# A change to a kernel

A Trainium2 kernel in raw Bass. Each change is traced through the code before it is run; then its result is given, and at the end why.

## The inputs

From the reference program:

~~~python
D_MODEL = 1024
BATCH = 1
SEQ = 512
DEPTH = 1
CHUNK = 64
Q_BLOCK = 128
HEAD_DIM = 64
N_HEADS_SPARSE = 8
N_HEADS_SB = 8
W_SPARSE = N_HEADS_SPARSE * HEAD_DIM
W_SB = N_HEADS_SB * HEAD_DIM
N_IDX_HEADS = 8
IDX_DIM = 64
INDEX_TOPK = 256
N_BUCKETS = 32
MAX_DISTANCE = 128
D_FF = -(-8 * D_MODEL // (3 * 256)) * 256
RMS_EPS = 1e-6
IN_SIZES = (W_SPARSE, W_SPARSE, W_SPARSE,
            N_IDX_HEADS * IDX_DIM, IDX_DIM, N_IDX_HEADS,
            W_SB, W_SB, W_SB,
            D_MODEL, D_MODEL)
IN_WIDTH = sum(IN_SIZES)
kernel_name = 'hybrid_dsa_stickbreaking_block'
_drawn_inputs = setup_inputs
def setup_inputs(seed: int = 0) -> dict:
    key = jax.random.key(seed)
    ks = jax.random.split(key, 16)
    f32 = jnp.float32
    def w(k, shape, fan_in):
        return jax.random.normal(k, shape, f32) * fan_in ** -0.5
    def gain(k):
        return 1.0 + 0.05 * jax.random.normal(k, (DEPTH, D_MODEL), f32)
    return {
        'x': jax.random.normal(ks[0], (BATCH, SEQ, D_MODEL), f32),
        'w_in': w(ks[1], (DEPTH, D_MODEL, IN_WIDTH), D_MODEL),
        'w_branch_sparse': w(ks[2], (DEPTH, W_SPARSE, D_MODEL), W_SPARSE),
        'w_branch_sb': w(ks[3], (DEPTH, W_SB, D_MODEL), W_SB),
        'w_out': w(ks[4], (DEPTH, D_MODEL, D_MODEL), D_MODEL),
        'w_gate_up': w(ks[5], (DEPTH, D_MODEL, 2 * D_FF), D_MODEL),
        'w_down': w(ks[6], (DEPTH, D_FF, D_MODEL), D_FF),
        'g_pre_mix': gain(ks[7]),
        'g_post_mix': gain(ks[8]),
        'g_pre_ffn': gain(ks[9]),
        'g_post_ffn': gain(ks[10]),
        'rel_bias': 0.5 * jax.random.normal(ks[11], (N_BUCKETS, N_HEADS_SPARSE), f32),
    }
def setup_inputs(seed=0):
    import zlib
    import numpy as np
    out = dict(_drawn_inputs(seed))
    spreads = {}
    factors = {}
    for name, (base, spread) in spreads.items():
        noise = np.random.default_rng([zlib.crc32(name.encode()), seed]).standard_normal(out[name].shape)
        drawn = base * np.exp(spread * noise) if base else spread * noise
        out[name] = __import__('jax').numpy.asarray(drawn.astype(out[name].dtype))
    for name, factor in factors.items():
        out[name] = (out[name] * factor).astype(out[name].dtype)
    return out
~~~

## The kernel

This version passes the check below. Parts that the changes do not touch are left out, as marked.

~~~python
import math
from contextlib import ExitStack
import numpy as np
import concourse.bass as bass
from concourse import mybir
F32 = mybir.dt.float32
F32R = mybir.dt.float32r
ACT = mybir.ActivationFunctionType
ALU = mybir.AluOpType
P = 128
D, S = 1024, 512
KC = D // P
TB = S // P
HD = 64
HEADS = 8
PAIRS = HEADS // 2
CHUNK = 64
TOPK = min(256, S // 4)
FF = -(-8 * D // (3 * 256)) * 256
# ... lines 20 to 25 stand in the diff
COL_QB = COL_KI + HD + HEADS
COL_KB, COL_VB = COL_QB + W, COL_QB + 2 * W
COL_GA = COL_QB + 3 * W
COL_GB = COL_GA + D
KW = HD + HEADS
# ... lines 31 to 36 left out
T_GA = T_QKA + 2 * PAIRS
T_GB = T_GA + KC
# ... lines 39 to 45 stand in the diff
ALL = 2 * HEADS
FILL = T_BR - T_FILL
GATES = T_GA - T_FILL
READ = PAIRS + 2
LAST = 4
# ... lines 51 to 57 left out
SHARE = 256
def fill_range(i, part):
    first = FIRST_FILL + i * sum(STEPS) + sum(STEPS[:part])
# ... lines 61 to 63 left out
def t5_bucket(rel):
    half = BUCKETS // 2
# ... lines 66 to 81 left out
def build(nc, first, gain_cols, first_kw, x, w_in, w_branch_sparse, w_branch_sb, w_out, w_gate_up, w_down,
          g_pre_mix, g_post_mix, g_pre_ffn, g_post_ffn, rel_bias, out):
    ctx = ExitStack()
    def sem(name):
        return ctx.enter_context(nc.semaphore(name))
    top = [0]
    def sb(name, cols, dt=F32, rows=P):
        shape = [rows] + (list(cols) if isinstance(cols, (list, tuple)) else [cols])
        t = nc.alloc_sbuf_tensor_at(name, shape, dt, offset=base + top[0])
        top[0] += -(-int(np.prod(shape[1:])) * 4 // 32) * 32
        return t
    base = -(-nc.sbuf_base // 512) * 512
    h_hi, h_lo = sb("h_hi", [KC, S], F32R), sb("h_lo", [KC, S], F32R)
    raw = sb("raw", [4, 1024])
    w_hi_at = top[0]
    w_hi, w_lo = sb("w_hi", [2, 1024], F32R), sb("w_lo", [2, 1024], F32R)
    ident = sb("ident", P)
    rel_in_rows = sb("rel_in_rows", HEADS, rows=BUCKETS)
    sumsq, var, std, rstd = (sb(n, 4 * TB + 1) for n in ("sumsq", "var", "std", "rstd"))
# ... lines 101 to 104 left out
    rel_far = sb("rel_far", 1, rows=HEADS)
    g_cols = sb("g_cols", KC)
    eps = sb("eps", 1)
    top[0] = zone1 = -(-top[0] // 512) * 512
# ... lines 109 to 113 left out
    zone2 = top[0]
# ... lines 115 to 123 left out
    end = top[0]
    top[0] = zone2
# ... lines 126 to 131 left out
    top[0] = zone2
    wi_t = sb("wi_t", S)
    r_row = sb("r_row", S)
    top[0] = ki_at
    x_square = sb("x_square", D)
    top[0] = w_hi_at
    warm, ones = sb("warm", P), sb("ones", P, F32R)
    r_hi, r_lo = sb("r_hi", TB, F32R), sb("r_lo", TB)
    top[0] = w_hi_at + 4 * D
    kw_raw = sb("kw_raw", [KC, KW])
    top[0] = w_hi_at + 4 * 2 * D
    wq_raw = sb("wq_raw", [RING, S])
    assert top[0] <= w_hi_at + 4 * 4 * D
    top[0] = zone2 - 4 * TRI
    kw_hi, kw_lo = sb("kw_hi", [KC, KW], F32R), sb("kw_lo", [KC, KW], F32R)
    assert top[0] <= zone2
    top[0] = zone1
# ... lines 149 to 152 left out
    top[0] = after_xg
    wv_hi, wv_lo = sb("wv_hi", [LAST, 1024], F32R), sb("wv_lo", [LAST, 1024], F32R)
    top[0] = heads_out
    wq_hi, wq_lo = sb("wq_hi", [KC, S], F32R), sb("wq_lo", [KC, S], F32R)
    top[0] = heads_out
    relu_buf = sb("relu_buf", [2, TRI])
    top[0] = heads_out
    keep_buf = sb("keep_buf", TRI)
    top[0] = heads_out + 4 * KC * S
    ends = sb("ends", TRI)
    top[0] = zone1
    wo_hi, wo_lo = sb("wo_hi", [LAST, D], F32R), sb("wo_lo", [LAST, D], F32R)
    wu_hi, wu_lo = sb("wu_hi", [2, D], F32R), sb("wu_lo", [2, D], F32R)
    top[0] = zone1
# ... lines 167 to 181 stand in the diff
    def bank(b, cols=512):
        return ps[:, b, 0:cols]
# ... lines 184 to 190 left out
    f_dram = nc.dram_tensor("f_dram", (HEADS, 384), F32, kind="Internal").ap()
    f_copies = nc.dram_tensor("f_copies", (HEADS, P, 384), F32, kind="Internal").ap()
# ... lines 193 to 204 stand in the diff
        "xg_hi_done", "xg_lo_done", "wq_hi_early_done", "wq_hi_done", "wq_lo_done")
    chunk_done, qi_rest_done = sems("chunk_done", "qi_rest_done")
    g_mix_in, g_ffn_in, g_out_in, wsb_in = sems("g_mix_in", "g_ffn_in", "g_out_in", "wsb_in")
    f_out, stored, toep_in = sem("f_out"), sem("stored"), sems("toep_in0", "toep_in1")
    raw_in, w_hi_done, w_lo_done, tile_done = sems("raw_in", "w_hi_done", "w_lo_done", "tile_done")
# ... lines 210 to 222 stand in the diff
    round_max, round_replaced, mask_done, far_masked = sems("round_max", "round_replaced", "mask_done", "far_masked")
    v_done, va_kept, vb_kept = sems("v_done", "va_kept", "vb_kept")
    qk_hi_done, q_lo_done, k_lo_done = sems("qk_hi_done", "q_lo_done", "k_lo_done")
    v_hi_done, v_lo_done, scores_done = sems("v_hi_done", "v_lo_done", "scores_done")
    out_done, o_hi_done, o_lo_done = sems("out_done", "o_hi_done", "o_lo_done")
    att_rest_done, att_out_done = sems("att_rest_done", "att_out_done")
    ends_done, keep_done, beta_done, scan_done = sems("ends_done", "keep_done", "beta_done", "scan_done")
    a_hi_done, a_lo_done = sems("a_hi_done", "a_lo_done")
    bias_mask_done, logits_done, neg_max_done, exp_done = sems("bias_mask_done", "logits_done", "neg_max_done", "exp_done")
    p_inv_done, probs_done, probs_turned = sems("p_inv_done", "probs_done", "probs_turned")
# ... lines 233 to 238 stand in the diff
    wup = w_gate_up[0].rearrange("(c p) n -> p c n", p=P)
    wbr = [w_branch_sparse[0].rearrange("(c p) n -> p c n", p=P),
           w_branch_sb[0].rearrange("(c p) n -> p c n", p=P)]
    block = ctx.enter_context(nc.Block())
    def at(i, n=1):
        return bass.ds(i, n)
    @block.sync
    def _(sp):
# ... lines 247 to 265 left out
        def pair(d, j, src, first=None):
            if not isinstance(d, int) or d >= 2:
                sp.wait_ge(w_lo_done, (d - 1) * 2)
            if not isinstance(d, int) or d >= 1:
                sp.wait_ge(raw_in, d * 32)
            if first:
                first(d, j)
            for u in range(2):
                dst, s = src(raw[:, at((d % 2) * 2 + u), :], j, u)
                sp.dma_start(dst, s).then_inc(raw_in, 16)
        def cols(w, first, step_j, step_u):
            def src(dst, j, u):
                return dst.rearrange("p o (c n) -> p (o c) n", c=KC), w[:, :, at(first + j * step_j + u * step_u, P)]
            return src
        def loop(first_tile, n, src):
            with sp.Fori(0, n) as j:
                pair(j + first_tile // 2, j, src)
        heads_b = cols(win, COL_QB, P, W)
        pair(T_QKB // 2, 0, heads_b)
        def v_rows(dst, j, u):
            d2 = dst.rearrange("p o (s n) -> p (o s) n", s=2)
            rows = w_in[0][at((2 * j + u) * P, P), :]
# ... lines 288 to 334 left out
        def rows(w):
            def src(dst, j, u):
                return dst.rearrange("p o n -> p (o n)"), w[at((2 * j + u) * P, P), :]
            return src
        for j in range(KC // 2):
            pair(T_OUT // 2 + j, j, rows(w_out[0]))
            if j < 2:
                sp.wait_ge(m_lo_done, 1)
                for t in (2 * j, 2 * j + 1):
                    sp.dma_start(x1[:, t, :], x_rows[:, t, :]).then_inc(x1_in[t], 16)
            if j == 2:
# ... lines 346 to 357 stand in the diff
        for n in range(2):
            sp.wait_ge(y_done[1], 2 + n)
            if n:
                sp.wait_ge(y_done[0], 3)
            half = slice(n * 512, (n + 1) * 512)
# ... lines 363 to 365 left out
    def _(pe):
        mm = nc.tensor.matmul
# ... lines 368 to 370 left out
        def chunk_mms(acc, slot, c, first, last, a_hi_, a_lo_, hi=w_hi, lo=w_lo):
# ... lines 372 to 376 left out
        def proj_part(acc, slot, c0, c1, hi=w_hi, lo=w_lo):
# ... lines 378 to 380 left out
        def proj_blocks(i, t0, t1):
            hi, lo = (w_hi, w_lo) if i < 2 else (wu_hi, wu_lo)
# ... lines 383 to 386 left out
        def token_block(t, slot, act_hi_, act_lo_, first, last, hi=w_hi, lo=w_lo):
# ... lines 388 to 392 left out
        def token_tile(slot, act_hi_, act_lo_, first, last, order=range(TB), before=None, signal=None,
                       hi=w_hi, lo=w_lo):
            for i, t in enumerate(order):
                if before:
                    before(i)
                ins = token_block(t, slot, act_hi_, act_lo_, first, last, hi, lo)
                if signal is not None and i < TB - 1:
                    ins.then_inc(signal, 1)
            return ins
# ... lines 402 to 408 left out
        def block_by_block(end, hi, lo, acts, ready, before=None, lead=LAST, blocks=TB):
# ... lines 410 to 427 left out
        def first_part(tile, u, t0, t1):
            if t0 == 0:
                weights(tile + u)
            pe.wait_ge(h_lo_done, t1)
# ... lines 432 to 438 stand in the diff
            for j in range(PAIRS):
                if first and j == PAIRS // 2:
                    pe.wait_ge(wq_hi_early_done, 1)
                ins = mm(bank(j), w[:, c, j * P:(j + 1) * P], act[:, c, :], start=first, stop=last)
# ... lines 443 to 449 stand in the diff
                mm(bank(7), ones[:, :], diag_lo, start=False, stop=True).then_inc(r_spread, 1)
# ... lines 451 to 468 left out
        for c in range(KC):
            acc = ps[0:KW, 6, :]
# ... lines 471 to 474 left out
        def indexer_scores(h):
# ... lines 476 to 487 left out
            for b in (3, 2, 1):
                n, rows = (b + 1) * P, slice(b * P, (b + 1) * P)
# ... lines 490 to 617 left out
        for c in range(KC // 2):
            pe.wait_ge(m_lo_done, c + 1)
            weights(T_OUT + c)
            token_tile(c % 2, m_hi[:, c, :], m_lo[:, c, :], c == 0, False,
                       order=(0, 2, 1, 3) if c == 0 else range(TB),
                       before=out_banks if c == 0 else None).then_inc(tile_done, 1)
# ... lines 624 to 634 left out
        def up(j):
            for u in range(2):
                for g in range(2):
                    weights(T_UP + 4 * j + 2 * u + g)
# ... lines 639 to 659 stand in the diff
                down(j * 2 + u, u, False)
        block_by_block(T_END, wd_hi, wd_lo, [(h_hi[:, i, :], h_lo[:, i, :]) for i in range(LAST)],
                       lambda i: activations(FC - LAST + i), lead=2, blocks=TB - 1)
        block_in_halves(TB - 1, wd_hi, wd_lo, [(h_hi[:, i, :], h_lo[:, i, :]) for i in range(LAST)])
# ... lines 664 to 674 stand in the diff
        def split_qk(i):
            g, h = i // 2, i % 2
            r = slice(HD * h, HD * h + HD)
# ... lines 678 to 692 left out
        def square(k, t, src, dst):
            run(dst, src, ACT.Square, accum_out=sumsq[:, k * TB + t:k * TB + t + 1]).then_inc(squared[k], 1)
# ... lines 695 to 723 left out
        sc.sem_inc(acc_free, PAIRS)
        sc.wait_ge(g_cols_in, 16)
        round_x(0)
# ... lines 727 to 733 stand in the diff
        for c in range(TB + 1, KC):
            round_x(c)
# ... lines 736 to 756 left out
        def split_value(c):
            hi, _, slot = value_slot(c)
# ... lines 759 to 842 left out
        def gate(slot):
# ... lines 844 to 881 left out
        split(T_OUT // 2 + 1, 1)
        for c in range(KC // 2, KC):
            sc.wait_ge(raw_in, (T_OUT + c) // 2 * 32 + 32)
            sc.wait_ge(m_lo_done, KC)
# ... lines 886 to 897 stand in the diff
        nc.scalar.preload_act_table(ACT.Sqrt)
        def square_out(t):
            square_sum(1, t, T_OUT + KC, 0)
# ... lines 901 to 921 left out
        second_norm(2)
        second_norm(3)
# ... lines 924 to 938 stand in the diff
            run(w_hi[:, u, :], raw[:, (T_UP + u) % 4, :], ACT.Copy).then_inc(w_hi_done, 1)
            if u == 0:
# ... lines 941 to 954 stand in the diff
            c = FC - LAST + i
            sc.wait_ge(raw_in, (T_DOWN + c) // 2 * 32 + 32)
            run(wd_hi[:, i, :], raw[:, (T_DOWN + c) % 4, :], ACT.Copy).then_inc(w_hi_done, 1)
# ... lines 958 to 964 stand in the diff
                sc.wait_ge(block_done, 2 * (TB - 1) + 1)
            else:
                sc.wait_ge(tile_done, T_END - LAST + 1)
            k = 4 * TB - 1 + n
            run(silu[:, n, :], bank(2 * TB - 2 + n), ACT.Square, accum_out=sumsq[:, k:k + 1]).then_inc(squared[3], 1)
        k = 4 * TB - 1
        sc.wait_ge(half_var, 1)
        sc.wait_ge(squared[3], TB + 1)
# ... lines 973 to 979 stand in the diff
        sub = ALU.subtract
        nc.gpsimd.memset(ones[:, :].bitcast(F32), 1.0).then_inc(const, 1)
        nc.gpsimd.memset(ident[:, :], 0.0).then_inc(const_gp, 1)
# ... lines 983 to 991 stand in the diff
            gp.wait_ge(w_lo_done, tiles)
            gp.wait_ge(q_lo_done, i + 2)
            gp.wait_ge(qk_hi_done, 3 * i + 1)
            nc.gpsimd.tensor_tensor(q_lo[r, h, :], proj[r, 2 * g, :], q_twice[r, h, :], sub).then_inc(q_lo_done, 1)
# ... lines 996 to 1031 left out
        def bias_part(first_run, end_run):
            for b, first, last in runs[first_run:end_run]:
                ins = nc.gpsimd.tensor_scalar(f_bias[:, first:last], rel_t[:, b:b + 1].to_broadcast([HEADS, last - first]),
                                              1.0, None, ALU.mult)
            return ins
# ... lines 1037 to 1043 stand in the diff
        gp.wait_ge(wq_lo_done, KC)
        nc.gpsimd.tensor_tensor(kw_lo[:, :, :], kw_raw[:, :, :], kw_hi[:, :, :], sub).then_inc(kw_lo_done, 1)
# ... lines 1046 to 1054 left out
        def split_value(c):
            hi, lo, slot = value_slot(c)
# ... lines 1057 to 1085 left out
        def split_fill(k):
            hi, lo, slot = fill_slot(k)
# ... lines 1088 to 1098 left out
        for i in range(ALL):
            first, end = fill_range(i, 0)
# ... lines 1101 to 1125 left out
        split(T_UP // 2, 0)
        split(T_UP // 2, 1)
        for u in range(2):
            gp.wait_ge(w_hi_done, T_UP + u + 3)
# ... lines 1130 to 1138 stand in the diff
            gp.wait_ge(w_hi_done, t + 1)
# ... lines 1140 to 1149 stand in the diff
        sub = ALU.subtract
        def inverse(k, t):
            i = slice(k * TB + t, k * TB + t + 1)
# ... lines 1153 to 1155 left out
        def scale_rows(k, t, dst, src, gain):
            inverse(k, t)
            stt(dst, src, rstd[:, k * TB + t:k * TB + t + 1], gain, ALU.mult, ALU.mult).then_inc(x_normed, 1)
        def rest_turned(t):
            ve.wait_ge(h_hi_done, t + 1)
# ... lines 1161 to 1168 stand in the diff
            stt(xg_lo[:, c, :], x_t[:, c, :], g_cols[:, c:c + 1], xg_hi[:, c, :], ALU.mult, sub).then_inc(xg_lo_done, 1)
        def make_h(c):
            if c >= 2:
                ve.wait_ge(xh_lo_done, c - 1)
            stt(bank(4 + c % 2), x_t[:, c, :], g_cols[:, c:c + 1], bank(7), ALU.mult, ALU.mult).then_inc(xh_made, 1)
        def rest_h(c):
            ve.wait_ge(xh_hi_done, c + 1)
            tt(h_lo[:, c, :], bank(4 + c % 2), h_hi[:, c, :], sub).then_inc(xh_lo_done, 1)
# ... lines 1177 to 1184 stand in the diff
            tt(qi_lo[:, t, :], bank(t), qi_hi[:, t, :], sub).then_inc(qi_rest_done, 1)
        def round_wq(c):
            ve.wait_ge(wq_in[c], 16)
            half = 0 if c else W // 2
# ... lines 1189 to 1198 left out
        rest_x(TB)
        ve.wait_ge(ident_turned, 1)
# ... lines 1201 to 1213 stand in the diff
        ve.wait_ge(r_spread, 1)
# ... lines 1215 to 1383 left out
        def two_banks(t):
            return ps[:, 2 * t:2 * t + 2, :].rearrange("p b n -> p (b n)")
        def scale_sum(dst, norm, t, gain):
            inverse(norm, t)
            stt(dst, two_banks(t), rstd[:, norm * TB + t:norm * TB + t + 1], gain[:, :],
                ALU.mult, ALU.mult).then_inc(y_normed, 1)
# ... lines 1390 to 1417 left out
        def up(j):
            for u in range(2):
                ve.wait_ge(silu_done, j * 2 + (u + 1))
                ve.wait_ge(tile_done, j * 4 + (T_UP + 2 * u + 2))
                tt(act[:, at(j * 2 + u), :], silu[:, at(u), :], ps[:, 2 * u + 1:2 * u + 2, :], ALU.mult).then_inc(act_done, 1)
        def rest_act(j):
# ... lines 1424 to 1433 stand in the diff
            c = FC - LAST + i
            ve.wait_ge(d_hi_done, c + 1)
# ... lines 1436 to 1445 stand in the diff
        tt(bank(2 * t), bank(2 * t), g_out_row[:, halves[0]], ALU.mult).then_inc(y_normed, 1)
        ts(var[:, i:i + 1], sumsq[:, i:i + 1], 1.0 / D, EPS, ALU.mult, ALU.add).then_inc(half_var, 1)
        ve.wait_ge(squared[3], TB + 1)
        tt(bank(2 * t + 1), bank(2 * t + 1), g_out_row[:, halves[1]], ALU.mult).then_inc(y_normed, 1)
        inverse(3, t)
        ve.wait_ge(y_normed, 2 * TB + 1)
        for n, cols in enumerate((512, 512 - SHARE)):
            if n:
                ve.wait_ge(share_scaled, 1)
            part = slice(n * 512, n * 512 + cols)
# ... lines 1456 to 1459 left out
def kernel(**inputs):
# ... lines 1461 to 1468 left out
    for name, a in laid.items():
        arrays[f"in_{name}"] = np.ascontiguousarray(a)
        args.append(nc.dram_tensor(f"in_{name}", a.shape, F32, kind="ExternalInput").ap())
    for name in _INS:
        a = np.ascontiguousarray(inputs[name])
        arrays[f"in_{name}"] = a
        args.append(nc.dram_tensor(f"in_{name}", a.shape, mybir.dt.from_np(a.dtype), kind="ExternalInput").ap())
    args.append(nc.dram_tensor("out", (1, S, D), F32, kind="ExternalOutput").ap())
    build(nc, *args)
    return run_bass_kernel_spmd(nc, [arrays], core_ids=[0]).results[0]["out"]
~~~

## The check

Each version is built for the chip and then run in the instruction-level simulator with its race detector on. The run must end, and the outputs must be finite and agree with the reference within bounds. A version can fail by a data race, a semaphore race, a deadlock, NaN or inf, wrong values, a read of memory that it has not written, or a refusal by the build. The simulator fills memory that was never written with NaN and refuses most reads of bytes that still belong to an earlier tile.

## Change 1, to the kernel above

~~~diff
--- before.py
+++ after.py
@@ -20,6 +20,9 @@
 FC = FF // P
 EPS = 1e-6
 BUCKETS, MAX_DISTANCE = 32, 128
+HALF = S // 2
+Q = KC // 2 * P
+SEVENS = FC - 4
 W = HEADS * HD
 COL_QA, COL_KA, COL_VA, COL_QI = 0, W, 2 * W, 3 * W
 COL_KI = 4 * W
@@ -39,7 +42,8 @@
 T_BR = T_GB + KC
 T_OUT = T_BR + KC
 T_UP = T_OUT + KC
-T_DOWN = T_UP + 2 * FC
+PLAIN = 4
+T_DOWN = T_UP + 2 * PLAIN
 T_END = T_DOWN + FC
 PACK = {4: 0, 3: 512, 1: 896, 2: 1024}
 TRI = 1280
@@ -167,15 +171,49 @@
     wd_hi, wd_lo = sb("wd_hi", [LAST, D], F32R), sb("wd_lo", [LAST, D], F32R)
     top[0] = zone1
     act = sb("act", [FC, S])
-    d_hi, d_lo = sb("d_hi", [2, S], F32R), sb("d_lo", [2, S], F32R)
-    silu = sb("silu", [2, S])
+    sets_at = top[0]
+    top[0] = sets_at + 4 * 3 * D
     y_buf = sb("y_buf", [TB, D])
-    g_mix_row, g_out_row, g_ffn_row = sb("g_mix_row", D), sb("g_out_row", D), sb("g_ffn_row", D)
+    rows_at = top[0]
+    g_mix_row = sb("g_mix_row", D)
+    top[0] += 4 * D
+    g_ffn_row = sb("g_ffn_row", D)
+    gate_2 = sb("gate_2", HALF)
     assert top[0] <= zone2
     top[0] = zone2
     m_hi, m_lo = sb("m_hi", [KC, S], F32R), sb("m_lo", [KC, S], F32R)
     x1 = sb("x1", [TB, D])
-    top[0] = end = max(end, top[0])
+    silu = sb("silu", [2, S])
+    p1_kept, p5_kept, u2, u3 = (sb(n, HALF) for n in ("p1_kept", "p5_kept", "u2", "u3"))
+    top[0] = sets_at
+    quart_hi, quart_lo = [sb("quart_hi0", 3 * Q, F32R)], [sb("quart_lo0", 3 * Q, F32R)]
+    sum_hi, sum_lo = [sb("sum_hi0", 4 * Q, F32R)], [sb("sum_lo0", 4 * Q, F32R)]
+    assert top[0] <= rows_at
+    top[0] = rows_at
+    quart_hi.append(sb("quart_hi1", 3 * Q, F32R))
+    quart_lo.append(sb("quart_lo1", 3 * Q, F32R))
+    assert top[0] <= zone2 - 4 * HALF
+    top[0] = w_hi_at
+    sum_hi.append(sb("sum_hi1", 4 * Q, F32R))
+    sum_lo.append(sb("sum_lo1", 4 * Q, F32R))
+    sums = []
+    for n in range(2):
+        top[0] = w_hi_at + 4 * 4 * Q if n else rows_at - 4 * 4 * Q
+        sums.append(sb(f"sums{n}", 4 * Q))
+    top[0] = sets_at
+    wn_hi, wn_lo = sb("wn_hi", [2, D], F32R), sb("wn_lo", [2, D], F32R)
+    d_hi, d_lo = sb("d_hi", [2, S], F32R), sb("d_lo", [2, S], F32R)
+    g_out_row = sb("g_out_row", D)
+    assert top[0] <= rows_at
+    top[0] = zone2
+    t_hi, t_lo = sb("t_hi", [4, KC // 2, HALF], F32R), sb("t_lo", [4, KC // 2, HALF], F32R)
+    top[0] = zone2 + 4 * KC * S
+    t_sums = sb("t_sums", [4, KC // 2, HALF])
+    top[0] = zone2
+    y_end = sb("y_end", [TB, D])
+    top[0] = zone1 + 4 * 8 * S
+    early, late = sb("early", [KC, HALF]), sb("late", [KC // 2, HALF])
+    top[0] = end
     f_bias = sb("f_bias", 384, rows=HEADS)
     ps = ctx.enter_context(nc.psum_tensor("ps", [P, 8, 512], F32))
     flat = ps[:, :, :].rearrange("p b n -> p (b n)")
@@ -193,12 +231,12 @@
     def sems(*names):
         return [sem(n) for n in names]
     diag_hi, diag_lo = h_lo[:, KC - 2, :], h_lo[:, KC - 1, :]
-    r_hi_done, r_lo_done = sem("r_hi_done"), sem("r_lo_done")
+    r_done = sem("r_done")
     x_in_got, x1_in = sems(*(f"x_in_got{t}" for t in range(TB))), sems(*(f"x1_in{t}" for t in range(TB)))
     small_in, kw_in, g_cols_in = sems("small_in", "kw_in", "g_cols_in")
     x_t_in, wq_in = sems(*(f"x_t_in{c}" for c in range(KC))), sems(*(f"wq_in{c}" for c in range(KC)))
     qi_twice_in = sems(*(f"qi_twice_in{t}" for t in range(PAIRS)))
-    warm_done, ident_turned, diag_done, r_spread, r_kept = sems("warm_done", "ident_turned", "diag_done", "r_spread", "r_kept")
+    ident_turned, diag_done, r_spread, r_kept = sems("ident_turned", "diag_done", "r_spread", "r_kept")
     wq_part_done = sem("wq_part_done")
     xh_made, xh_hi_done, xh_lo_done, ki_scaled = sems("xh_made", "xh_hi_done", "xh_lo_done", "ki_scaled")
     xg_hi_done, xg_lo_done, wq_hi_early_done, wq_hi_done, wq_lo_done = sems(
@@ -210,13 +248,13 @@
     acc_free = sem("acc_free")
     squared, root_done, inverse_done = (
         sems(*(f"{n}{k}" for k in range(4))) for n in ("squared", "root_done", "inverse_done"))
-    eps_set = sem("eps_set")
+    warm_eps_set = sem("warm_eps_set")
     x_normed, block_turned, h_hi_done, h_lo_done = sems("x_normed", "block_turned", "h_hi_done", "h_lo_done")
     block_done, y_normed, x1_done = sems("block_done", "y_normed", "x1_done")
     share_scaled = sem("share_scaled")
     y_done, half_var = sems("y_done0", "y_done1"), sem("half_var")
     const, const_gp, edges_done = sems("const", "const_gp", "edges_done")
-    small_turned, far_kept, small_kept = sems("small_turned", "far_kept", "small_kept")
+    small_turned, small_kept = sems("small_turned", "small_kept")
     kw_hi_done, kw_lo_done, kw_done, wi_done, w_tok_done = sems("kw_hi_done", "kw_lo_done", "kw_done", "wi_done", "w_tok_done")
     wi_t_done, ki_hi_done, ki_halves_done, qi_hi_done, ki_zeroed = sems("wi_t_done", "ki_hi_done", "ki_halves_done", "qi_hi_done", "ki_zeroed")
     idx_scores, idx_relu, idx_summed = sems("idx_scores", "idx_relu", "idx_summed")
@@ -233,6 +271,10 @@
     sigmoid_done, gated, mixed, summed = sems("sigmoid_done", "gated", "mixed", "summed")
     m_hi_done, m_lo_done = sems("m_hi_done", "m_lo_done")
     silu_done, act_done, d_hi_done, d_lo_done = sems("silu_done", "act_done", "d_hi_done", "d_lo_done")
+    early_made, t_hi_done, t_done = sems("early_made", "t_hi_done", "t_done")
+    up_in, sum_made, parts_hi_done, parts_lo_done, last_lo_done = sems(
+        "up_in", "sum_made", "parts_hi_done", "parts_lo_done", "last_lo_done")
+    product_done, product_kept, summed_up = sems("product_done", "product_kept", "summed_up")
     out_rows = out[0].rearrange("(t p) d -> p t d", p=P)
     x_rows = x[0].rearrange("(t p) d -> p t d", p=P)
     win = w_in[0].rearrange("(c p) n -> p c n", p=P)
@@ -346,12 +388,39 @@
                 sp.wait_ge(m_lo_done, KC)
                 sp.dma_start(g_mix_row[:, :], g_post_mix[0:1, :].partition_broadcast(P)).then_inc(g_mix_in, 16)
                 sp.dma_start(g_ffn_row[:, :], g_pre_ffn[0:1, :].partition_broadcast(P)).then_inc(g_ffn_in, 16)
-        for j in range(2):
+        for j in range(PLAIN):
             pair(T_UP // 2 + j, j, cols(wup, 0, P, FF))
-        sp.dma_start(g_out_row[:, :], g_post_ffn[0:1, :].partition_broadcast(P)).then_inc(g_out_in, 16)
-        with sp.Fori(2, FC) as j:
-            pair(j + T_UP // 2, j, cols(wup, 0, P, FF))
-        loop(T_DOWN, FC // 2, rows(w_down[0]))
+        def quarters(p, v):
+            gate, up_ = (raw[:, 2 * v + u, :].rearrange("p (c n) -> p c n", c=KC) for u in range(2))
+            sp.dma_start(gate, wup[:, :, at(p * P + PLAIN * P, P)]).then_inc(up_in, 16)
+            for k in range(2):
+                half = slice(KC // 2 * (1 - k), KC // 2 * (2 - k))
+                sp.dma_start(up_[:, KC // 2 * k:KC // 2 * k + KC // 2, :],
+                             wup[:, half, at(p * P + (PLAIN * P + FF), P)]).then_inc(up_in, 16)
+        def raw_free(n):
+            sp.wait_ge(sum_made, n * 4)
+            sp.wait_ge(parts_lo_done, n * 3)
+            sp.wait_ge(last_lo_done, n)
+        sp.wait_ge(raw_in, T_DOWN * 16)
+        for p in range(2):
+            sp.wait_ge(w_lo_done, T_DOWN - 2 + 2 * p)
+            if p:
+                sp.wait_ge(up_in, 48)
+            quarters(p, p)
+        with sp.Fori(1, SEVENS // 2) as j:
+            for v in range(2):
+                sp.wait_ge(up_in, j * 96 + 48 * v)
+                raw_free(j * 2 + (v - 1))
+                quarters(j * 2 + v, v)
+        sp.wait_ge(up_in, 48 * SEVENS)
+        for k in range(2):
+            raw_free(SEVENS - 1 + k)
+            pair(T_DOWN // 2 + k, k, rows(w_down[0]))
+            if k == 0:
+                sp.wait_ge(product_done, 7 * (SEVENS - 1))
+                sp.dma_start(g_out_row[:, :], g_post_ffn[0:1, :].partition_broadcast(P)).then_inc(g_out_in, 16)
+        with sp.Fori(2, FC // 2) as j:
+            pair(j + T_DOWN // 2, j, rows(w_down[0]))
         for t in range(TB - 1):
             sp.wait_ge(y_done[t // 2], t % 2 + 1)
             sp.dma_start(out_rows[:, t, :], x1[:, t, :]).then_inc(stored, 16)
@@ -432,7 +501,7 @@
             ins = proj_blocks(u, t0, t1)
             if t1 == TB:
                 ins.then_inc(tile_done, 1)
-        pe.wait_ge(warm_done, 1)
+        pe.wait_ge(warm_eps_set, 1)
         for _ in range(WARM):
             mm(bank(4)[:, 0:P], warm[:, :], warm[:, :], start=True, stop=True)
         def first_pass(w, act, c, first, last):
@@ -443,7 +512,7 @@
             return ins
         for c in range(KC):
             if c == TB + 1:
-                pe.wait_ge(small_kept, 1)
+                pe.wait_ge(small_kept, 2)
                 pe.wait_ge(diag_done, 1)
                 mm(bank(7), ones[:, :], diag_hi, start=True, stop=False)
                 pe.wait_ge(diag_done, 2)
@@ -639,21 +708,66 @@
                     if g == 0:
                         pe.wait_ge(act_done, 2 * j + u + 1)
                     proj_part(bank(2 * u + g), g, 0, KC).then_inc(tile_done, 1)
-        with pe.Fori(1, FC // 2) as j:
-            up(j)
+        up(1)
+        def product(acc, hi, lo, first_col, b_hi, b_lo, first):
+            for c in range(KC // 2):
+                col = slice(first_col + c * P, first_col + (c + 1) * P)
+                mm(acc, hi[:, col], b_hi[:, c, :], start=first and c == 0, stop=False, skip_group_check=True)
+                mm(acc, hi[:, col], b_lo[:, c, :], start=False, stop=False, skip_group_check=True)
+                ins = mm(acc, lo[:, col], b_hi[:, c, :], start=False, stop=c == KC // 2 - 1, skip_group_check=True)
+            return ins
+        def h_quarter(k, t):
+            part = slice(KC // 2 * k, KC // 2 * (k + 1)), slice(HALF * t, HALF * (t + 1))
+            return h_hi[:, part[0], part[1]], h_lo[:, part[0], part[1]]
+        def t_sum(i):
+            return t_hi[:, i, :, :], t_lo[:, i, :, :]
+        def seven(p, v):
+            first_bank = 4 - 4 * v
+            a, b1, c, b2 = (bank(first_bank + n, HALF) for n in range(4))
+            q_hi_, q_lo_, s_hi_, s_lo_ = quart_hi[v], quart_lo[v], sum_hi[v], sum_lo[v]
+            pe.wait_ge(parts_hi_done, p * 3 + 1)
+            pe.wait_ge(parts_lo_done, p * 3 + 1)
+            pe.wait_ge(silu_done, p * 2 + 1)
+            product(a, q_hi_, q_lo_, 0, *h_quarter(0, 0), True).then_inc(product_done, 1)
+            pe.wait_ge(parts_hi_done, p * 3 + 2)
+            pe.wait_ge(parts_lo_done, p * 3 + 2)
+            pe.wait_ge(summed_up, p * 5 + 1)
+            product(b1, s_hi_, s_lo_, Q, *t_sum(2), True).then_inc(product_done, 1)
+            pe.wait_ge(summed_up, p * 5 + 4)
+            product(c, s_hi_, s_lo_, 0, *t_sum(0), True).then_inc(product_done, 1)
+            pe.wait_ge(parts_hi_done, p * 3 + 3)
+            pe.wait_ge(parts_lo_done, p * 3 + 3)
+            pe.wait_ge(summed_up, p * 5 + 5)
+            product(b2, s_hi_, s_lo_, 2 * Q, *t_sum(1), True).then_inc(product_done, 1)
+            pe.wait_ge(product_kept, p * 2 + 1)
+            product(a, q_hi_, q_lo_, Q, *h_quarter(1, 0), False).then_inc(product_done, 1)
+            pe.wait_ge(product_kept, p * 2 + 2)
+            product(c, s_hi_, s_lo_, 3 * Q, *h_quarter(1, 1), False).then_inc(product_done, 1)
+            pe.wait_ge(last_lo_done, p + 1)
+            pe.wait_ge(summed_up, p * 5 + 12)
+            product(b2, q_hi_, q_lo_, 2 * Q, *t_sum(3), False).then_inc(product_done, 1)
+        pe.wait_ge(t_hi_done, 5)
+        pe.wait_ge(t_done, 8)
+        seven(0, 0)
+        pe.wait_ge(act_done, 2 + PLAIN)
+        with pe.Fori(0, SEVENS // 2 - 1) as j:
+            for v in (1, 0):
+                seven(j * 2 + (2 - v), v)
+        seven(SEVENS - 1, 1)
         def activations(c):
             pe.wait_ge(d_hi_done, c + 1)
             pe.wait_ge(d_lo_done, c + 1)
         def down(c, u, first, order=range(TB), before=None):
             weights(c + T_DOWN)
             activations(c)
-            token_tile(u, d_hi[:, u, :], d_lo[:, u, :], first, False, order=order, before=before).then_inc(tile_done, 1)
+            token_tile(u, d_hi[:, u, :], d_lo[:, u, :], first, False, order=order, before=before,
+                       hi=wn_hi, lo=wn_lo).then_inc(tile_done, 1)
         def down_banks(i):
             if i == 0:
                 pe.wait_ge(act_done, 1 + FC)
-            if i == TB - 1:
+            if i == TB // 2:
                 pe.wait_ge(act_done, 2 + FC)
-        down(0, 0, True, order=(0, 2, 3, 1), before=down_banks)
+        down(0, 0, True, order=(2, 3, 0, 1), before=down_banks)
         down(1, 1, False)
         with pe.Fori(1, (FC - LAST) // 2) as j:
             for u in range(2):
@@ -664,11 +778,11 @@
     @block.scalar
     def _(sc):
         run = nc.scalar.activation
-        def split(d, u):
+        def split(d, u, hi=w_hi):
             sc.wait_ge(raw_in, d * 32 + 32)
             if not isinstance(d, int) or d >= 1:
                 sc.wait_ge(tile_done, d * 2 + (u - 1))
-            run(w_hi[:, at(u), :], raw[:, at((d % 2) * 2 + u), :], ACT.Copy).then_inc(w_hi_done, 1)
+            run(hi[:, at(u), :], raw[:, at((d % 2) * 2 + u), :], ACT.Copy).then_inc(w_hi_done, 1)
         def read_out(t, u, slot, scale):
             sc.wait_ge(tile_done, t + 1)
             run(proj[:, at(slot), :], ps[:, at(u), :], ACT.Copy, scale=scale).then_inc(acc_free, 1)
@@ -727,7 +841,7 @@
         for c in range(1, TB + 1):
             round_x(c)
             square_x(c - 1)
-        sc.wait_ge(eps_set, 1)
+        sc.wait_ge(warm_eps_set, 2)
         sc.wait_ge(ident_turned, 1)
         sc.wait_ge(squared[0], TB)
         run(bank(5)[:, P:P + TB], sumsq[:, 0:TB], ACT.Sqrt, scale=1.0 / D, bias=eps[:, 0:1]).then_inc(root_done[0], 1)
@@ -886,12 +1000,12 @@
             run(wo_hi[:, c - KC // 2, :], raw[:, (T_OUT + c) % 4, :], ACT.Copy).then_inc(w_hi_done, 1)
         def two_banks(t):
             return ps[:, 2 * t:2 * t + 2, :].rearrange("p b n -> p (b n)")
-        def square_sum(k, t, end_tile, blocks):
+        def square_sum(k, t, end_tile, blocks, left=y_buf):
             if t < TB - 1:
                 sc.wait_ge(block_done, blocks + t + 1)
             else:
                 sc.wait_ge(tile_done, end_tile)
-            square(k, t, two_banks(t), y_buf[:, t, :])
+            square(k, t, two_banks(t), left[:, t, :])
         def square_x1(t):
             sc.wait_ge(x1_done, t + 1)
             square(2, t, x1[:, t, :], y_buf[:, t, :])
@@ -924,15 +1038,10 @@
         round_turned(2)
         nc.scalar.preload_act_table(ACT.Silu)
         round_turned(3)
-        def round_act(c, u):
-            sc.wait_ge(act_done, c + 3)
-            run(d_hi[:, at(u), :], act[:, at(c), :], ACT.Copy).then_inc(d_hi_done, 1)
-        def up(j):
-            for u in range(2):
-                split(j * 2 + (T_UP // 2 + u + 1), 0)
-                sc.wait_ge(act_done, j * 2 + (u + 1))
-                run(silu[:, u, :], bank(2 * u), ACT.Silu).then_inc(silu_done, 1)
-                split(j * 2 + (T_UP // 2 + u + 1), 1)
+        def halves_of(k):
+            return ps[:, 4 + k:7 + k:2, :].rearrange("p t (c n) -> p c t n", n=P)
+        sc.wait_ge(h_lo_done, TB)
+        run(late[:, :, :].rearrange("p c (t n) -> p c t n", n=P), halves_of(0), ACT.Copy).then_inc(t_hi_done, 1)
         sc.wait_ge(raw_in, T_UP // 2 * 32 + 96)
         for u in range(2):
             sc.wait_ge(tile_done, T_UP + u + 1)
@@ -941,14 +1050,68 @@
                 run(silu[:, 0, :], bank(0), ACT.Silu).then_inc(silu_done, 1)
         sc.wait_ge(tile_done, T_UP + 3)
         run(silu[:, 1, :], bank(2), ACT.Silu).then_inc(silu_done, 1)
-        with sc.Fori(1, FC // 2 - 1) as j:
-            up(j)
+        for n in range(2):
+            sc.wait_ge(t_done, 2 * n + 2)
+            for i in (2 * n, 2 * n + 1):
+                run(t_hi[:, i, :, :], t_sums[:, i, :, :], ACT.Copy).then_inc(t_hi_done, 1)
+        def quarters_hi(p, v):
+            sc.wait_ge(up_in, p * 48 + 48)
+            run(quart_hi[v][:, 0:2 * Q], raw[:, 2 * v, :], ACT.Copy)
+            run(quart_hi[v][:, 2 * Q:3 * Q], raw[:, 2 * v + 1, 0:Q], ACT.Copy).then_inc(parts_hi_done, 1)
+        def sums_hi(p, v, n):
+            sc.wait_ge(sum_made, p * 4 + (2 * n + 2))
+            part = slice(2 * Q * n, 2 * Q * (n + 1))
+            run(sum_hi[v][:, part], sums[v][:, part], ACT.Copy).then_inc(parts_hi_done, 1)
+        split(T_UP // 2 + 3, 0)
+        sc.wait_ge(act_done, 3)
+        run(silu[:, 0, :], bank(0), ACT.Silu).then_inc(silu_done, 1)
+        split(T_UP // 2 + 3, 1)
+        quarters_hi(0, 0)
+        sums_hi(0, 0, 0)
+        sums_hi(0, 0, 1)
+        sc.wait_ge(tile_done, T_DOWN - 1)
+        sc.wait_ge(act_done, 4)
+        run(silu[:, 1, :], bank(2), ACT.Silu).then_inc(silu_done, 1)
+        def first_kept(p, v):
+            sc.wait_ge(product_done, p * 7 + 1)
+            run(p1_kept[:, :], bank(4 - 4 * v, HALF), ACT.Copy).then_inc(product_kept, 1)
+        def fifth_kept(p, v):
+            sc.wait_ge(product_done, p * 7 + 3)
+            run(p5_kept[:, :], bank(4 - 4 * v + 2, HALF), ACT.Copy).then_inc(product_kept, 1)
+        def silu_gates(p, v):
+            sc.wait_ge(product_done, p * 7 + 5)
+            sc.wait_ge(act_done, p + (2 + PLAIN))
+            run(silu[:, 0, 0:HALF], bank(4 - 4 * v, HALF), ACT.Silu).then_inc(silu_done, 1)
+            sc.wait_ge(summed_up, p * 5 + 14)
+            run(silu[:, 0, HALF:S], gate_2[:, :], ACT.Silu).then_inc(silu_done, 1)
+        def window(p, v):
+            quarters_hi(p + 1, 1 - v)
+            first_kept(p, v)
+            fifth_kept(p, v)
+            sums_hi(p + 1, 1 - v, 0)
+            sums_hi(p + 1, 1 - v, 1)
+            silu_gates(p, v)
+        sc.wait_ge(tile_done, T_DOWN)
+        window(0, 0)
+        with sc.Fori(0, SEVENS // 2 - 1) as j:
+            for v in (1, 0):
+                sc.wait_ge(product_done, j * 14 + 7 * (2 - v))
+                window(j * 2 + (2 - v), v)
+        def round_act(c, u):
+            sc.wait_ge(act_done, c + 3)
+            run(d_hi[:, at(u), :], act[:, at(c), :], ACT.Copy).then_inc(d_hi_done, 1)
+        p = SEVENS - 1
+        sc.wait_ge(product_done, 7 * p)
+        split(T_DOWN // 2, 0, wn_hi)
+        first_kept(p, 1)
+        split(T_DOWN // 2, 1, wn_hi)
+        fifth_kept(p, 1)
         round_act(0, 0)
         round_act(1, 1)
-        up(FC // 2 - 1)
+        silu_gates(p, 1)
         with sc.Fori(0, (FC - LAST) // 2 - 1) as j:
             for u in range(2):
-                split(j + (T_DOWN // 2 + 1), u)
+                split(j + (T_DOWN // 2 + 1), u, wn_hi)
                 round_act(j * 2 + (u + 2), u)
         sc.wait_ge(d_lo_done, 2 * LAST)
         for i in range(LAST):
@@ -958,7 +1121,7 @@
             run(h_hi[:, i, :], act[:, c, :], ACT.Copy).then_inc(d_hi_done, 1)
         nc.scalar.preload_act_table(ACT.Sqrt)
         for t in range(TB - 1):
-            square_sum(3, t, T_END, TB - 1)
+            square_sum(3, t, T_END, TB - 1, y_end)
             root(3, t)
         for n in range(2):
             if n == 0:
@@ -973,7 +1136,7 @@
         run(std[:, k:k + 1], sumsq[:, k + 1:k + 2], ACT.Sqrt, scale=1.0 / D, bias=var[:, k:k + 1]).then_inc(root_done[3], 1)
         sc.wait_ge(inverse_done[3], TB)
         sc.wait_ge(y_normed, 2 * TB + 1)
-        run(y_buf[:, TB - 1, D - SHARE:D], bank(2 * TB - 1)[:, 512 - SHARE:512], ACT.Copy,
+        run(y_end[:, TB - 1, D - SHARE:D], bank(2 * TB - 1)[:, 512 - SHARE:512], ACT.Copy,
             scale=rstd[:, k:k + 1]).then_inc(share_scaled, 1)
     @block.gpsimd
     def _(gp):
@@ -983,9 +1146,9 @@
         gp.wait_ge(const_gp, 1)
         nc.gpsimd.affine_select(ident[:, :], ident[:, :], pattern=[[-1, P]], base=0, channel_multiplier=1,
                                 compare_op=ALU.not_equal, fill=1.0).then_inc(const, 1)
-        def split(d, u):
+        def split(d, u, hi=w_hi, lo=w_lo):
             gp.wait_ge(w_hi_done, d * 2 + (u + 1))
-            nc.gpsimd.tensor_tensor(w_lo[:, at(u), :], raw[:, at((d % 2) * 2 + u), :], w_hi[:, at(u), :], sub).then_inc(w_lo_done, 1)
+            nc.gpsimd.tensor_tensor(lo[:, at(u), :], raw[:, at((d % 2) * 2 + u), :], hi[:, at(u), :], sub).then_inc(w_lo_done, 1)
         def split_qk(i, tiles):
             g, h = i // 2, i % 2
             r = slice(HD * h, HD * h + HD)
@@ -1037,7 +1200,7 @@
         for c in range(KC):
             rest_wq(c)
             if c == 2:
-                gp.wait_ge(small_kept, 1)
+                gp.wait_ge(small_kept, 2)
             if 2 <= c < KC - 1:
                 bias_part(4 * (c - 2), 4 * (c - 1))
         gp.wait_ge(kw_hi_done, 1)
@@ -1130,9 +1293,25 @@
             if u == 0:
                 gp.wait_ge(x_normed, 2)
             nc.gpsimd.tensor_tensor(wu_lo[:, u, :], raw[:, (T_UP + 2 + u) % 4, :], wu_hi[:, u, :], sub).then_inc(w_lo_done, 1)
-        with gp.Fori(T_UP // 2 + 2, (T_END - LAST) // 2) as d:
+        gp.wait_ge(x_normed, TB)
+        for k in range(2):
+            part = slice(KC // 2 * k, KC // 2 * (k + 1))
+            nc.gpsimd.tensor_tensor(early[:, part, :], h_hi[:, part, 0:HALF], h_lo[:, part, 0:HALF],
+                                    ALU.add).then_inc(early_made, 1)
+        for d in range(T_UP // 2 + 2, T_DOWN // 2):
             for u in range(2):
                 split(d, u)
+        def last_quarter(p, v):
+            gp.wait_ge(parts_hi_done, p * 3 + 1)
+            part = slice(2 * Q, 3 * Q)
+            nc.gpsimd.tensor_tensor(quart_lo[v][:, part], raw[:, 2 * v + 1, 0:Q], quart_hi[v][:, part],
+                                    sub).then_inc(last_lo_done, 1)
+        with gp.Fori(0, SEVENS // 2) as j:
+            for v in range(2):
+                last_quarter(j * 2 + v, v)
+        with gp.Fori(T_DOWN // 2, (T_END - LAST) // 2) as d:
+            for u in range(2):
+                split(d, u, wn_hi, wn_lo)
         gp.wait_ge(d_lo_done, 4 * LAST)
         for i in range(LAST):
             t = T_END - LAST + i
@@ -1140,10 +1319,10 @@
             nc.gpsimd.tensor_tensor(wd_lo[:, i, :], raw[:, t % 4, :], wd_hi[:, i, :], sub).then_inc(w_lo_done, 1)
         for t in range(2):
             gp.wait_ge(y_normed, TB + t + 1)
-            nc.gpsimd.tensor_tensor(x1[:, t, :], x1[:, t, :], y_buf[:, t, :], ALU.add).then_inc(y_done[0], 1)
+            nc.gpsimd.tensor_tensor(x1[:, t, :], x1[:, t, :], y_end[:, t, :], ALU.add).then_inc(y_done[0], 1)
         gp.wait_ge(share_scaled, 1)
         t, share = TB - 1, slice(D - SHARE, D)
-        nc.gpsimd.tensor_tensor(x1[:, t, share], x1[:, t, share], y_buf[:, t, share], ALU.add).then_inc(y_done[0], 1)
+        nc.gpsimd.tensor_tensor(x1[:, t, share], x1[:, t, share], y_end[:, t, share], ALU.add).then_inc(y_done[0], 1)
     @block.vector
     def _(ve):
         stt, tt, ts = nc.vector.scalar_tensor_tensor, nc.vector.tensor_tensor, nc.vector.tensor_scalar
@@ -1161,8 +1340,8 @@
             b = 2 * t
             tt(h_lo[:, :, t * P:(t + 1) * P], flat[:, b * 512:(b + 2) * 512].rearrange("p (c n) -> p c n", n=P),
                h_hi[:, :, t * P:(t + 1) * P], sub).then_inc(h_lo_done, 1)
-        nc.vector.memset(warm[:, :], 0.0).then_inc(warm_done, 1)
-        nc.vector.memset(eps[:, :], EPS).then_inc(eps_set, 1)
+        nc.vector.memset(warm[:, :], 0.0).then_inc(warm_eps_set, 1)
+        nc.vector.memset(eps[:, :], EPS).then_inc(warm_eps_set, 1)
         ve.sem_inc(act_done, 2)
         def rest_x(c):
             ve.wait_ge(xg_hi_done, c + 1)
@@ -1177,8 +1356,8 @@
         def rel_kept():
             far = t5_bucket(-MAX_DISTANCE - 1)
             ve.wait_ge(small_turned, 1)
-            nc.vector.tensor_copy(rel_far[:, :], ps[0:HEADS, 7, far:far + 1]).then_inc(far_kept, 1)
-            ve.wait_ge(far_kept, 1)
+            nc.vector.tensor_copy(rel_far[:, :], ps[0:HEADS, 7, far:far + 1]).then_inc(small_kept, 1)
+            ve.wait_ge(small_kept, 1)
             ts(rel_t[:, :], ps[0:HEADS, 7, 0:BUCKETS], rel_far[:, 0:1], None, sub).then_inc(small_kept, 1)
         def rest_qi(t):
             ve.wait_ge(qi_hi_done, t + 1)
@@ -1201,13 +1380,13 @@
         ve.wait_ge(root_done[0], 1)
         nc.vector.reciprocal(rstd[:, 0:TB], bank(5)[:, P:P + TB]).then_inc(inverse_done[0], 1)
         ve.wait_ge(inverse_done[0], 1)
-        nc.vector.tensor_copy(r_hi[:, :], rstd[:, 0:TB]).then_inc(r_hi_done, 1)
-        ve.wait_ge(r_hi_done, 1)
+        nc.vector.tensor_copy(r_hi[:, :], rstd[:, 0:TB]).then_inc(r_done, 1)
+        ve.wait_ge(r_done, 1)
         turned = bank(5, P).unsqueeze(1).to_broadcast([P, TB, P])
         tt(diag_hi.rearrange("p (t n) -> p t n", n=P), turned,
            r_hi[:, :].unsqueeze(2).to_broadcast([P, TB, P]), ALU.mult).then_inc(diag_done, 1)
-        tt(r_lo[:, :], rstd[:, 0:TB], r_hi[:, :], sub).then_inc(r_lo_done, 1)
-        ve.wait_ge(r_lo_done, 1)
+        tt(r_lo[:, :], rstd[:, 0:TB], r_hi[:, :], sub).then_inc(r_done, 1)
+        ve.wait_ge(r_done, 2)
         tt(diag_lo.rearrange("p (t n) -> p t n", n=P), turned,
            r_lo[:, :].unsqueeze(2).to_broadcast([P, TB, P]), ALU.mult).then_inc(diag_done, 1)
         rest_x(TB + 1)
@@ -1424,10 +1603,113 @@
             for u in range(2):
                 ve.wait_ge(d_hi_done, j * 2 + (u + 1))
                 tt(d_lo[:, at(u), :], act[:, at(j * 2 + u), :], d_hi[:, at(u), :], sub).then_inc(d_lo_done, 1)
-        with ve.Fori(0, FC // 2 - 1) as j:
-            up(j)
+        ve.wait_ge(early_made, 2)
+        ve.wait_ge(t_hi_done, 1)
+        def t_plain(i):
+            return t_sums[:, i, :, :]
+        def in_blocks(part):
+            return part.rearrange("p c (t n) -> p c t n", n=P)
+        late_down = ps[:, 5:8:2, :].rearrange("p t (c n) -> p c t n", n=P)
+        tt(t_plain(0), early[:, 0:KC // 2, :], late[:, :, :], sub).then_inc(t_done, 1)
+        tt(in_blocks(t_plain(1)), late_down, in_blocks(late[:, :, :]), sub).then_inc(t_done, 1)
+        ve.wait_ge(t_done, 1)
+        for t in range(2):
+            col = slice(t * P, (t + 1) * P)
+            ins = stt(t_plain(2)[:, :, col], t_plain(0)[:, :, col], -1.0, late_down[:, :, t, :], ALU.mult, sub)
+        ins.then_inc(t_done, 1)
+        ve.wait_ge(t_done, 3)
+        stt(t_plain(3), t_plain(2), -1.0, early[:, KC // 2:KC, :], ALU.mult, sub).then_inc(t_done, 1)
+        up(0)
+        def t_rest(i):
+            ve.wait_ge(t_hi_done, i + 2)
+            ve.wait_ge(t_done, 4)
+            tt(t_lo[:, i, :, :], t_plain(i), t_hi[:, i, :, :], sub).then_inc(t_done, 1)
+        for i in range(4):
+            t_rest(i)
+        def quarter(v, n):
+            return raw[:, 2 * v + n // 2, n % 2 * Q:(n % 2 + 1) * Q]
+        def sum_of(p, v, i, x_, y_, made=None):
+            if made:
+                ve.wait_ge(sum_made, p * 4 + made)
+            tt(sums[v][:, i * Q:(i + 1) * Q], x_, y_, ALU.add).then_inc(sum_made, 1)
+        def sum_part(v, i):
+            return sums[v][:, i * Q:(i + 1) * Q]
+        def first_sums(p, v):
+            ve.wait_ge(up_in, p * 48 + 48)
+            sum_of(p, v, 0, quarter(v, 3), quarter(v, 2))
+            sum_of(p, v, 2, quarter(v, 0), quarter(v, 3))
+        def second_sum(p, v):
+            sum_of(p, v, 1, sum_part(v, 0), quarter(v, 0), 1)
+        def third_sum(p, v):
+            sum_of(p, v, 3, sum_part(v, 1), quarter(v, 1), 3)
+        def quarters_rest(p, v):
+            ve.wait_ge(parts_hi_done, p * 3 + 1)
+            tt(quart_lo[v][:, 0:2 * Q], raw[:, 2 * v, :], quart_hi[v][:, 0:2 * Q], sub).then_inc(parts_lo_done, 1)
+        def sums_rest(p, v, n):
+            ve.wait_ge(sum_made, p * 4 + 4)
+            ve.wait_ge(parts_hi_done, p * 3 + (n + 2))
+            part = slice(2 * Q * n, 2 * Q * (n + 1))
+            tt(sum_lo[v][:, part], sums[v][:, part], sum_hi[v][:, part], sub).then_inc(parts_lo_done, 1)
+        def products(v):
+            return (bank(4 - 4 * v + n, HALF) for n in range(4))
+        def sum_u2(p, v):
+            ve.wait_ge(product_kept, p * 2 + 1)
+            ve.wait_ge(product_done, p * 7 + 2)
+            ve.wait_ge(summed_up, p * 5 + 10)
+            tt(u2[:, :], bank(4 - 4 * v + 1, HALF), p1_kept[:, :], ALU.add).then_inc(summed_up, 1)
+        def sum_u3(p, v):
+            ve.wait_ge(product_done, p * 7 + 4)
+            ve.wait_ge(summed_up, p * 5 + 11)
+            tt(u3[:, :], bank(4 - 4 * v + 3, HALF), u2[:, :], ALU.add).then_inc(summed_up, 1)
+        def up_2(p):
+            ve.wait_ge(product_kept, p * 2 + 2)
+            ve.wait_ge(summed_up, p * 5 + 12)
+            ve.wait_ge(act_done, p + (2 + PLAIN))
+            tt(silu[:, 1, HALF:S], u3[:, :], p5_kept[:, :], ALU.add).then_inc(summed_up, 1)
+        def gate_two(p, v):
+            ve.wait_ge(product_done, p * 7 + 6)
+            ve.wait_ge(silu_done, p * 2 + PLAIN)
+            tt(gate_2[:, :], bank(4 - 4 * v + 2, HALF), u2[:, :], ALU.add).then_inc(summed_up, 1)
+        def finish_pair(p, v):
+            ve.wait_ge(product_done, p * 7 + 7)
+            tt(silu[:, 1, 0:HALF], bank(4 - 4 * v + 3, HALF), u2[:, :], ALU.add).then_inc(summed_up, 1)
+            ve.wait_ge(silu_done, p * 2 + (PLAIN + 2))
+            ve.wait_ge(summed_up, p * 5 + 15)
+            stt(act[:, at(p + PLAIN), :], silu[:, 1, :], -1.0, silu[:, 0, :], ALU.mult, ALU.mult).then_inc(act_done, 1)
+        first_sums(0, 0)
+        second_sum(0, 0)
+        third_sum(0, 0)
+        quarters_rest(0, 0)
+        sums_rest(0, 0, 0)
+        sums_rest(0, 0, 1)
+        up(1)
+        ve.sem_inc(summed_up, 10)
+        def window(p, v):
+            n, w = p + 1, 1 - v
+            first_sums(n, w)
+            sum_u2(p, v)
+            second_sum(n, w)
+            quarters_rest(n, w)
+            sum_u3(p, v)
+            up_2(p)
+            third_sum(n, w)
+            sums_rest(n, w, 0)
+            gate_two(p, v)
+            sums_rest(n, w, 1)
+        ve.wait_ge(tile_done, T_DOWN)
+        window(0, 0)
+        with ve.Fori(0, SEVENS // 2 - 1) as j:
+            for v in (1, 0):
+                finish_pair(j * 2 + (1 - v), 1 - v)
+                window(j * 2 + (2 - v), v)
+        p = SEVENS - 1
+        finish_pair(p - 1, 0)
+        sum_u2(p, 1)
+        sum_u3(p, 1)
+        up_2(p)
         rest_act(0)
-        up(FC // 2 - 1)
+        gate_two(p, 1)
+        finish_pair(p, 1)
         with ve.Fori(1, (FC - LAST) // 2) as j:
             rest_act(j)
         for i in range(LAST):
@@ -1436,10 +1718,10 @@
             tt(h_lo[:, i, :], act[:, c, :], h_hi[:, i, :], sub).then_inc(d_lo_done, 1)
         ve.wait_ge(g_out_in, 16)
         for t in range(TB - 1):
-            scale_sum(y_buf[:, t, :], 3, t, g_out_row)
+            scale_sum(y_end[:, t, :], 3, t, g_out_row)
         ve.wait_ge(x1_done, TB)
         ve.wait_ge(y_normed, TB + TB - 1)
-        tt(x1[:, TB - 2, :], x1[:, TB - 2, :], y_buf[:, TB - 2, :], ALU.add).then_inc(y_done[1], 1)
+        tt(x1[:, TB - 2, :], x1[:, TB - 2, :], y_end[:, TB - 2, :], ALU.add).then_inc(y_done[1], 1)
         t, i = TB - 1, 4 * TB - 1
         halves = [slice(n * 512, (n + 1) * 512) for n in range(2)]
         ve.wait_ge(squared[3], TB)
~~~

### Trace

1. The hunks, in order.
 - Constants: HALF=256, Q=512, SEVENS=FC-4. FF=2816, so FC=22 and SEVENS=18. PLAIN=4, and T_DOWN becomes T_UP+8.
 - SBUF layout: quart, sum, sums, t, wn, d, y_end, early and late regions, with silu moved.
 - Semaphores: r_hi/r_lo merge into r_done, warm/eps into warm_eps_set, and far_kept into small_kept. New ones are early_made, up_in, sum_made, parts_*, last_lo_done, product_*, summed_up and t_*.
 - sync: quarter loads into raw, `raw_free`, g_out_row moved.
 - PE: `seven` replaces most of `up`. Banks 4..7 serve v=0 and 0..3 serve v=1.
 - scalar: late/t_hi copies, quarters_hi, sums_hi, product copies, SiLU.
 - gpsimd: early, last_quarter, wn split.
 - vector: t sums, quarter sums, product sums, act, y_end.

2. Merged semaphores. `warm_eps_set`, `r_done` and `small_kept` each get both increments from vector in queue order. The waits are 1 then 2, and `wait_ge(small_kept, 2)` replaces the old final count. The Trainium skill's PSUM page states that the VectorE queue is strict FIFO. No other engine increments them, so this closes.

3. Layout in bytes. From sets_at: quart_hi0 is 0..6144, quart_lo0 ends at 12288, sum_hi0 at 20480 and sum_lo0 at 28672. rows_at is sets_at+12288+16384=28672, so the first assert holds with equality. quart_hi1 and quart_lo1 take rows_at..+12288, exactly the three row slots, leaving gate_2's 1024 bytes. sums0 starts at rows_at-8192=20480, on top of sum_lo0. Does that corrupt it? `sums_rest` writes sum_lo[part] from sums[part] at the same addresses, so it is elementwise in place. sums1 and sum_lo1 coincide the same way at w_hi_at+8192. t_sums lies on t_lo, also in place. The total against zone2 rests on lines left out.

4. Raw loads. quarters(0,0) adds 48 to `up_in`, and the 48 is awaited before quarters(1,1). At j=1 the waits are 96 and raw_free(1), then 144 and raw_free(2). At j=8 they are 768 with raw_free(15), then 816 with raw_free(16). Only one group is in flight at a time, so full counts are unambiguous. After 864, raw_free(17) frees slots 0,1 and raw_free(18) frees slots 2,3. This needs T_DOWN//2 even; T_QKA and other bases are left out. raw_free covers the sums, the vector remainders and the gpsimd remainder. The vector and gpsimd remainders each wait for `parts_hi_done`, which also covers the scalar read.

5. PE and vector product counts. `summed_up` starts at 10. For p=0 it becomes 11 (u2), 12 (u3), 13 (up_2), 14 (gate_two), 15 (finish). `product(b2, ... first=False)` waits 12, so u3 has read that bank. Accumulation into a waits `product_kept` 1 and into c waits 2, so both copies precede it. For p=17, `summed_up` 97 means the same u3 read. PSUM use within a product set is ordered.

6. Reuse of sums and sum_hi. In window(p), `first_sums(p+1,1-v)` writes the buffer that seven(p-1) read. finish_pair(p-1) waits `product_done` 7p first. Scalar waits j*14+7*(2-v), which is 7p as well. window(0) waits tile_done T_DOWN, so the old w_hi/w_lo readers are finished. Closed.

7. Which count marks which quarter sum? Vector runs `sum_of(p, v, 0, ...)`, then `sum_of(p, v, 2, ...)`, both in `first_sums`; then `second_sum` makes index 1 and `third_sum` makes index 3. At p=0, sum_made is 1 for index 0, 2 for index 2, 3 for index 1 and 4 for index 3. The `made` arguments agree: second_sum waits 1 and third_sum waits 3.

8. Does sums_hi wait for that order? It says `sc.wait_ge(sum_made, p * 4 + (2 * n + 2))` and reads `slice(2 * Q * n, 2 * Q * (n + 1))`. For n=0 the read is columns 0..1023, indices 0 and 1, after count 2. Count 2 proves indices 0 and 2. Index 1, columns 512..1023, is written by the instruction that brings the count to 3. For n=1 the wait is 4, which covers everything.

9. Could another wait order the index 1 write ahead of the scalar read? At startup scalar runs quarters_hi(0,0), which waits only up_in 48, then sums_hi(0,0,0). The preceding `act_done` 3 comes from vector's up(0), earlier than first_sums. No other wait stands between them. Vector runs first_sums(0,0) and then second_sum(0,0), whose own wait is sum_made 1. So the write of sums0[512:1024] and the ACT.Copy read are unordered.

10. Is the overlap only theoretical? Both sides start from up_in 48. Two 512-element fp32 adds take about 1.4 µs at one element per cycle, and the third runs to about 2.1 µs. Scalar's 1024-element and 512-element copies end near 1.6 to 1.7 µs, inside that third add.

11. Middle trip, p=8, v=0: scalar reaches sums_hi(9,1,0) after product_done 59 and waits sum_made 38. Vector makes 37 and 38 in first_sums(9,1), then sum_u2(8,0), then index 1 as 39. product_done 59 needs PE's third product only, whose waits (summed_up 44, parts counts of p=8) do not include sum 39. The gap repeats there. On the last trip, window(16), sums_hi(17,1,0) waits 70 while index 1 is increment 71.

12. Later consumers do not mend it. `sums_rest` waits parts_hi_done p*3+2, so it orders the scalar read before the in-place overwrite. The problem is the earlier writer.

13. Remaining places. The t path: t_sums 0 and 1 are complete at t_done 2, and 2 and 3 at t_done 4, in the index order the t_hi copies use. `t_rest` waits t_done 4 before overwriting in place. early covers act chunks 8..11 and late covers 12..13, and these are read before act of p≥4 is written. g_out_row waits product_done 119, so set 0 is no longer read. Down weights into wn_hi wait product_done 119 for the same reason.

14. Weighing. The unordered pair on sums, columns Q..2Q, is present on every schedule and at every p, first at p=0. It would also leave wrong high parts if lost, but the race detector should object to the access itself first. The forecast is a data race between vector's second_sum and scalar's sums_hi.

Verdict before the run: it fails with a data race (chance of passing: 4 in 100).

### Result

The version failed with a data race.

~~~text
RaceCondition: Single-core race (core 0)
READ(sums0_142) without proper synchronization with prior op WRITE(sums0_142) which is DVE instruction #445, but this READ is only synchronized with DVE instructions through #444.
Prior Instruction I-6303 : DVE TensorTensor wait:S[sum_made]>=1 out=[dt.float32@sums0_142_set+512:[[2048, 128], [1, 512]]] in=[dt.float32@sums0_142_set:[[2048, 128], [1, 512]], dt.float32@raw_51_set:[[4096, 128], [1, 512]]] op=AluOpType.add  update:S[sum_made]++1
Current Instruction I-4749 : ACT Activation wait:S[sum_made]>=2 out=[dt.float32r@sum_hi0_136_set:[[2048, 128], [1, 1024]]] in=[dt.float32@sums0_142_set:[[2048, 128], [1, 1024]], 0, 1, 0] func=ActivationFunctionType.Copy  update:S[parts_hi_done]++1
~~~

## Trying a fix

Step 8 found it: I-4749 is `sums_hi(0, 0, 0)` with its `sum_made` wait of 2, and I-6303 is `second_sum(0, 0)`, writing `sums0` from column 512. Waiting for `p * 4 + 3` there counts that write for every `p`.

~~~diff
--- before.py
+++ after.py
@@ -1060,5 +1060,5 @@
             run(quart_hi[v][:, 2 * Q:3 * Q], raw[:, 2 * v + 1, 0:Q], ACT.Copy).then_inc(parts_hi_done, 1)
         def sums_hi(p, v, n):
-            sc.wait_ge(sum_made, p * 4 + (2 * n + 2))
+            sc.wait_ge(sum_made, p * 4 + (n + 3))
             part = slice(2 * Q * n, 2 * Q * (n + 1))
             run(sum_hi[v][:, part], sums[v][:, part], ACT.Copy).then_inc(parts_hi_done, 1)
~~~

The waits become 3 for `n` 0 and 4, as before, for `n` 1, so each copy follows both sums that it reads. No cycle arises: before `second_sum` vector needs only `first_kept` and the second product, neither of which waits for this `sums_hi`. The printed waits on banks, `raw` and the product sums recount well. What remains is an overlap or count in left-out lines that this race hid. Chance of passing: 84 in 100.

The patched version passed the check.

The pass confirms that the new wait cures the fault; the patched version was not run on a chip. Making index 1 ahead of index 2, with `third_sum` waiting 2, is an untested alternative. The forecast's "vector needs only `first_kept` and the second product" is false: `first_sums` also waits `up_in`, and `sum_u2` waits `summed_up`. Neither closes a cycle.

## Why change 1 failed

A wait proves only the increments that it counts and what is ordered before them, and those increments follow the order in which the code makes the pieces, not their indices. Before the change the up-projection had no such sums: `split` copied a loaded tile after its `raw_in` wait. The Trainium skill's overview says that the engines run in parallel and synchronize only through semaphores, so a chip can read stale columns into `sum_hi`; how wrong the output would become was not run.

The trace in hindsight. Steps 7 to 9 decided it; steps 7 and 8 hold, as does the recount for later trips in step 11. Step 9's conclusion holds too, but its "No other wait stands between them" leaves out the `raw_in` and `tile_done` waits of `split(T_UP // 2 + 3, 1)`, which scalar passes between the `act_done` wait and `quarters_hi(0, 0)`; neither follows the index 1 add. The start in step 10, both engines together from `up_in` 48, is a guess: the message proves missing order, not a measured overlap. Step 3's total against `zone2` and step 4's parity of `T_DOWN//2` rested on left-out lines. The message names the p=0 pair; the later trips follow from the same arithmetic. The patched version passed, so no second fault showed.

To carry over. When one semaphore counts several pieces, list which piece each increment stands for in the order in which the code makes them, and check that every piece in the slice is ordered before its read, by that wait or by another.
